# A change to a kernel

A Trainium2 kernel in Tile. Each change is traced through the code before it is run; then its result is given, and at the end why.

## The inputs

From the reference program:

~~~python
D_MODEL = 1024
BATCH = 1
SEQ = 1024
DEPTH = 1
CHUNK = 64
Q_BLOCK = 128
SB_HEADS = 8
SB_HEAD_DIM = 64
SB_WIDTH = SB_HEADS * SB_HEAD_DIM
GLA_HEADS = 4
GLA_KEY_WIDTH = D_MODEL // 2
GLA_VALUE_WIDTH = D_MODEL
GLA_DK = GLA_KEY_WIDTH // GLA_HEADS
GLA_DV = GLA_VALUE_WIDTH // GLA_HEADS
GLA_GATE_RANK = 16
GLA_GATE_TAU = 16.0
D_FF = 4 * D_MODEL
EPS = 1e-6
SPLIT_SIZES = (SB_WIDTH, SB_WIDTH, SB_WIDTH,
               GLA_KEY_WIDTH, GLA_KEY_WIDTH, GLA_VALUE_WIDTH, GLA_VALUE_WIDTH, GLA_GATE_RANK,
               D_MODEL, D_MODEL)
D_IN = 3 * SB_WIDTH + 2 * GLA_KEY_WIDTH + 2 * GLA_VALUE_WIDTH + GLA_GATE_RANK + 2 * D_MODEL
kernel_name = 'hybrid_stickbreak_gla_sqrelu_block'
_drawn_inputs = setup_inputs
def setup_inputs(seed: int = 0) -> dict:
    key = jax.random.key(seed)
    ks = jax.random.split(key, 16)
    f32 = jnp.float32
    def w(k, shape, fan_in):
        return jax.random.normal(k, shape, f32) * (fan_in ** -0.5)
    def gain(k, shape):
        return 1.0 + 0.02 * jax.random.normal(k, shape, f32)
    return {
        'x': jax.random.normal(ks[0], (BATCH, SEQ, D_MODEL), f32),
        'norm_mix': gain(ks[1], (DEPTH, D_MODEL)),
        'w_in': w(ks[2], (DEPTH, D_MODEL, D_IN), D_MODEL),
        'w_gate_up': w(ks[3], (DEPTH, GLA_GATE_RANK, GLA_KEY_WIDTH), GLA_GATE_RANK),
        'b_gate_up': 0.1 * jax.random.normal(ks[4], (DEPTH, GLA_KEY_WIDTH), f32),
        'gla_norm': gain(ks[5], (DEPTH, GLA_DV)),
        'w_proj_sb': w(ks[6], (DEPTH, SB_WIDTH, D_MODEL), SB_WIDTH),
        'w_proj_gla': w(ks[7], (DEPTH, GLA_VALUE_WIDTH, D_MODEL), GLA_VALUE_WIDTH),
        'w_out': w(ks[8], (DEPTH, D_MODEL, D_MODEL), D_MODEL),
        'norm_mlp': gain(ks[9], (DEPTH, D_MODEL)),
        'w_ff1': w(ks[10], (DEPTH, D_MODEL, D_FF), D_MODEL),
        'w_ff2': w(ks[11], (DEPTH, D_FF, D_MODEL), D_FF),
        'norm_final': gain(ks[12], (D_MODEL,)),
    }
def setup_inputs(seed=0):
    import zlib
    import numpy as np
    out = dict(_drawn_inputs(seed))
    spreads = {}
    factors = {'norm_mix': 3.29,
     'b_gate_up': 3.939,
     'gla_norm': 8.0,
     'norm_mlp': 10.855,
     'norm_final': 8.254}
    for name, (base, spread) in spreads.items():
        noise = np.random.default_rng([zlib.crc32(name.encode()), seed]).standard_normal(out[name].shape)
        drawn = base * np.exp(spread * noise) if base else spread * noise
        out[name] = __import__('jax').numpy.asarray(drawn.astype(out[name].dtype))
    for name, factor in factors.items():
        out[name] = (out[name] * factor).astype(out[name].dtype)
    return out
~~~

## The kernel

This version passes the check below. Parts that the changes do not touch are left out, as marked.

~~~python
from contextlib import ExitStack
import concourse.bass as bass
import concourse.tile as tile
from concourse import mybir
from concourse.masks import make_identity
from concourse._compat import with_exitstack
F32 = mybir.dt.float32
F32R = mybir.dt.float32r
I32 = mybir.dt.int32
AF = mybir.ActivationFunctionType
ALU = mybir.AluOpType
PSUM = bass.MemoryType.PSUM
DRAM = bass.MemoryType.DRAM
P = 128
T = 1024
D = 1024
NT = T // P
KT = D // P
HALF = 512
FF = 4096
NF = FF // P
EPS = 1e-6
SB_PAIRS = 4
SB_D = 64
G_HEADS = 4
DV = 256
RANK = 16
TAU = 16.0
LEVELS = (64, 32, 16, 8, 4, 2)
GLA_FILL = (1, 1, 0, 1, 1, 0, 1, 3)
VG_AHEAD = 1
VG_START = 2
MASK_AFTER = 4
WG_AFTER = 2
SB_GATES = (1, 2, 1)
SB_FILL = ((1, 1, 1, 1, 2, 2, 2, 2), (0, 1, 2, 1, 1, 1, 1, 1), (0, 1, 1, 1, 1, 1, 0, 1), (0, 2, 1, 2, 2, 1, 1, 1))
SBQ, SBK, SBV = 0, 512, 1024
GQ, GK, GV, GO, GL = 1536, 2048, 2560, 3584, 4608
GATE_A, GATE_B = 4624, 5648
@with_exitstack
def hybrid_block_kernel(ctx, tc, x, norm_mix, w_in, w_gate_up, b_gate_up, gla_norm, w_proj_sb, w_proj_gla,
                        w_out, norm_mlp, w_ff1, w_ff2, norm_final, out):
    nc = tc.nc
    x, out = x[0], out[0]
    w_in, w_gate_up, w_proj_sb, w_proj_gla = w_in[0], w_gate_up[0], w_proj_sb[0], w_proj_gla[0]
    w_out, w_ff1, w_ff2 = w_out[0], w_ff1[0], w_ff2[0]
    const = ctx.enter_context(tc.tile_pool(name="const", bufs=1))
    wp = ctx.enter_context(tc.tile_pool(name="wp", bufs=2))
    dram = ctx.enter_context(tc.tile_pool(name="dram", bufs=1, space=DRAM))
    small = ctx.enter_context(tc.tile_pool(name="small", bufs=4))
    nc.scalar.preload_act_table_set("natural_log_exp_and_others")
    ident = const.tile([P, P], F32, name="ident")
    make_identity(nc, ident)
    mhalf = const.tile([P, 1], F32, name="mhalf")
    nc.vector.memset(mhalf, -0.5)
    one = const.tile([P, 1], F32, name="one")
    nc.vector.memset(one, 1.0)
    mix_b = dram.tile([KT, P, T], F32, name="mix_b")
    gate_a = dram.tile([KT, P, T], F32, name="gate_a")
    gate_b = dram.tile([KT, P, T], F32, name="gate_b")
    o_gla = dram.tile([KT, P, T], F32, name="o_gla")
    o_sb = [dram.tile([P, T], F32, name=f"o_sb{p}") for p in range(SB_PAIRS)]
    x2_d = [dram.tile([P, D], F32, name=f"x2_d{tt}") for tt in range(NT)]
    def split_sb(hi, lo, src, hi_eng, lo_eng=nc.vector):
        if hi_eng is nc.scalar:
            nc.scalar.copy(out=hi, in_=src)
        else:
            hi_eng.tensor_copy(out=hi, in_=src)
        lo_eng.tensor_tensor(out=lo, in0=src, in1=hi.bitcast(F32), op=ALU.subtract)
    def load_w(shape, pieces, pool=None, tag="w", lo_eng=nc.vector, bufs=2):
        pool = pool or wp
        raw = wp.tile(shape, F32, tag="raw", name="raw", bufs=2)
        for dst, src in pieces(raw):
            nc.sync.dma_start(out=dst, in_=src)
        hi = pool.tile(shape, F32R, tag=tag + "hi", name="whi", bufs=bufs)
        lo = pool.tile(shape, F32R, tag=tag + "lo", name="wlo", bufs=bufs)
        split_sb(hi, lo, raw, nc.scalar, lo_eng)
        return hi, lo
    def load_cols(w, c0, nk=KT):
        return load_w([P, nk, P], lambda r: [(r, w[:, c0:c0 + P].rearrange("(k p) c -> p k c", p=P))])
    def load_nat(w, c0, pool=None, tag="w", lo_eng=nc.vector):
        return [load_w([P, 4, DV], lambda r: [(r, w[kh * 512:(kh + 1) * 512, c0:c0 + DV].rearrange("(k p) c -> p k c", p=P))],
                       pool=pool, tag=tag, lo_eng=lo_eng)
                for kh in range(2)]
    rstd_ins = []
    def rstd_of(ss, n):
        ms = small.tile([P, 1], F32, tag="ms", name="ms")
        if n == 1:
            nc.vector.tensor_scalar(out=ms, in0=ss, scalar1=EPS, scalar2=None, op0=ALU.add)
        else:
            nc.vector.scalar_tensor_tensor(out=ms, in0=ss[:, 0:1], scalar=EPS, in1=ss[:, 1:2], op0=ALU.add, op1=ALU.add)
        r = small.tile([P, 1], F32, tag="rstd", name="rstd")
        rstd_ins.append(nc.gpsimd.tensor_tensor(out=r, in0=ms, in1=mhalf, op=ALU.pow).ins)
        return r
    def square_sum(out, in_, ss, n):
        return nc.scalar.activation(out=out, in_=in_, func=AF.Square, scale=float(n) ** -0.5, accum_out=ss).ins
    def mm3(ps, sh, sl, mh, ml, first, last):
        nc.tensor.matmul(ps, lhsT=sh, rhs=mh, start=first, stop=False)
        nc.tensor.matmul(ps, lhsT=sh, rhs=ml, start=False, stop=False)
        nc.tensor.matmul(ps, lhsT=sl, rhs=mh, start=False, stop=last)
    big = ctx.enter_context(tc.tile_pool(name="big", bufs=1))
    def big_tiles(shape, name):
        return [tuple(big.tile(shape, F32R, tag=f"big_{t}{i}", name=f"{name}_{t}{i}") for t in ("hi", "lo")) for i in range(2)]
    ht = big_tiles([P, KT, HALF], "ht")
    ps_fill = ctx.enter_context(tc.tile_pool(name="ps_fill", bufs=2, space=PSUM))
    ps_stack = ExitStack()
    ps = ps_stack.enter_context(tc.tile_pool(name="ps", bufs=1, space=PSUM))
    def bank(shape, tag, bufs=1, name="bank"):
        return ps.tile(shape, F32, tag=tag, name=name, bufs=bufs)
    def transpose_hl(src, dst, tags, bufs=1):
        for kg in range(2):
            pt = (ps_fill if tags[kg] == "fill" else ps).tile([P, 4, P], F32, tag=tags[kg], name="pt", bufs=bufs)
            for j in range(4):
                nc.tensor.transpose(pt[:, j, :], src[kg][:, j * P:(j + 1) * P], ident)
            hi, lo = dst(kg)
            nc.scalar.copy(out=hi, in_=pt)
            nc.vector.tensor_tensor(out=lo, in0=pt, in1=hi.bitcast(F32), op=ALU.subtract)
    def proj_t(w, half):
        whi, wlo = w
        acc = ps_fill.tile([P, HALF], F32, tag="fill", name="mmt")
        hh, hl = ht[half]
        for k in range(KT):
            mm3(acc, whi[:, k, :], wlo[:, k, :], hh[:, k, :], hl[:, k, :], k == 0, k == KT - 1)
        return acc
    def proj_n(w, tt, n, ring="mm"):
        if ring == "fill":
            acc = ps_fill.tile([P, n], F32, tag="fill", name="mmn")
        else:
            acc = bank([P, n], "mm", 2, "mmn")
        sl = slice(tt % 4 * P, (tt % 4 + 1) * P)
        hh, hl = ht[tt // 4]
        per = KT // len(w)
        for k in range(KT):
            whi, wlo = w[k // per]
            mm3(acc, hh[:, k, sl], hl[:, k, sl], whi[:, k % per, :], wlo[:, k % per, :], k == 0, k == KT - 1)
        return acc
    stage = ctx.enter_context(tc.tile_pool(name="stage", bufs=2))
    fillers = []
    def fill(n=1):
        for _ in range(min(n, len(fillers))):
            fillers.pop(0)()
    def queue_unit(load, halves):
        w = []
        def half_unit(i):
            if not w:
                w.append(load())
            halves(w[0], i)
        for i in range(2):
            fillers.append(lambda i=i: half_unit(i))
    def queue_gate(c0, dst):
        def halves(w, half):
            acc = proj_t(w, half)
            raw = stage.tile([P, HALF], F32, tag="gate", name="gate", bufs=2)
            nc.scalar.copy(out=raw, in_=acc)
            nc.sync.dma_start(out=dst[:, half * HALF:(half + 1) * HALF], in_=raw)
        queue_unit(lambda: load_cols(w_in, c0), halves)
    gates = [(GATE_B + ct * P, gate_b[ct]) for ct in range(KT)] + [(GATE_A + ct * P, gate_a[ct]) for ct in range(KT)]
    gla_stack = ExitStack()
    gc = gla_stack.enter_context(tc.tile_pool(name="gc", bufs=1))
    gw = gla_stack.enter_context(tc.tile_pool(name="gw", bufs=1))
    NLEV = 7
    glow = gc.tile([96, T], F32R, name="glow")
    nc.gpsimd.memset(glow.bitcast(F32), 0.0)
    g_mix = []
    x_tiles = []
    norm_ins = dict(act=[], dve=[])
    def load_x(tt):
        halves = []
        for j in range(2):
            xt = gw.tile([P, HALF], F32, tag="lev", name="xt", bufs=NLEV)
            queue = nc.scalar if tt == 0 and j == 1 else nc.sync
            queue.dma_start(out=xt, in_=x[tt * P:(tt + 1) * P, j * HALF:(j + 1) * HALF])
            halves.append(xt)
        x_tiles.append(halves)
    def norm_in(tt):
        halves = x_tiles[tt]
        ss = small.tile([P, 2], F32, tag="ss2", name="ss2")
        for j in range(2):
            junk = gw.tile([P, HALF], F32, tag="tmp", name="junk", bufs=2)
            ins = square_sum(junk, halves[j], ss[:, j:j + 1], D)
        norm_ins["act"].append(ins)
        r = rstd_of(ss, 2)
        for j in range(2):
            ins = nc.vector.scalar_tensor_tensor(out=halves[j], in0=halves[j], scalar=r, in1=g_mix[j], op0=ALU.mult, op1=ALU.mult)
        norm_ins["dve"].append(ins.ins)
        sl = slice(tt % 4 * P, (tt % 4 + 1) * P)
        hh, hl = ht[tt // 4]
        transpose_hl(halves, lambda kg: (hh[:, kg * 4:kg * 4 + 4, sl], hl[:, kg * 4:kg * 4 + 4, sl]),
                     (("sc", "tr"), ("st", "o"))[tt % 2])
    def load_vo(h, j, lo_eng=nc.vector):
        def pieces(r):
            rows = slice(2 * j * P, 2 * (j + 1) * P)
            return [(r[:, :, i * DV:(i + 1) * DV], w_in[rows, c0 + h * DV:c0 + (h + 1) * DV].rearrange("(k p) c -> p k c", p=P))
                    for i, c0 in enumerate((GV, GO))]
        return load_w([P, 2, 2 * DV], pieces, pool=gw, tag="wvo", lo_eng=lo_eng, bufs=4)
    load_x(0)
    ones_row = gw.tile([1, P], F32, tag="ktl", name="ones_row", bufs=1)
    nc.vector.memset(ones_row, 1.0)
    for j, tag in enumerate(("qhh", "qhl")):
        g_raw = gw.tile([1, HALF], F32, tag=tag, name="g_raw", bufs=1)
        nc.scalar.dma_start(out=g_raw, in_=norm_mix[:, j * HALF:(j + 1) * HALF])
        pg = bank([P, HALF], "mm", 2, "pg")
        nc.tensor.matmul(pg, lhsT=ones_row, rhs=g_raw, start=True, stop=True)
        g = gw.tile([P, HALF], F32, tag="cs", name="g_mix", bufs=2)
        nc.vector.tensor_copy(out=g, in_=pg)
        g_mix.append(g)
    load_x(1)
    norm_in(0)
    load_x(2)
    vo = [load_vo(0, j, (nc.vector, nc.vector)[j]) for j in range(2)]
    for tt in range(1, NT):
        if tt + 2 < NT:
            load_x(tt + 2)
        norm_in(tt)
        if tt in (1, 2):
            vo.append(load_vo(0, tt + 1, nc.gpsimd))
    with tc.issue_after(norm_ins["act"][WG_AFTER]):
        bias_g = gc.tile([P, G_HEADS], F32, name="bias_g")
        nc.scalar.dma_start(out=bias_g, in_=b_gate_up[0].rearrange("(h p) -> p h", p=P))
        gain = gc.tile([P, 2], F32, name="gain")
        nc.scalar.dma_start(out=gain, in_=gla_norm[0].rearrange("(j p) -> p j", p=P))
        wg_raw = gw.tile([96, 512], F32, tag="lev", name="wg_raw", bufs=NLEV)
        nc.gpsimd.memset(wg_raw, 0.0)
        for b0 in (0, 32, 64):
            nc.scalar.dma_start(out=wg_raw[b0:b0 + RANK, :], in_=w_gate_up)
    with tc.issue_after(norm_ins["dve"][WG_AFTER]):
        wg = gc.tile([96, 512], F32R, name="wg")
# ... lines 228 to 230 left out
    with tc.issue_after(rstd_ins[MASK_AFTER]):
        for H in (32, 16, 8, 4, 2, 1):
            nb = 64 // H
            mf = gw.tile([P, nb, H], F32, tag="on", name="mf", bufs=2)
# ... lines 235 to 239 left out
            mi = gc.tile([P, nb, H], I32, name=f"mask{H}")
            nc.vector.tensor_copy(out=mi, in_=mf)
            masks[H] = mi
        ones = gc.tile([P, P], F32R, name="ones")
        nc.gpsimd.memset(ones.bitcast(F32), 1.0)
    keep = gc.tile([P, 4, P], F32, name="keep")
    nc.gpsimd.memset(keep, 1.0)
    nc.gpsimd.memset(keep[:, :, 0:1], 0.0)
    wl_raw = gw.tile([P, KT, RANK], F32, tag="on", name="wl_raw", bufs=2)
    nc.scalar.dma_start(out=wl_raw, in_=w_in[:, GL:GL + RANK].rearrange("(k p) c -> p k c", p=P))
    wl = gw.tile([P, KT, 48], F32R, tag="lev", name="wl", bufs=NLEV)
    nc.gpsimd.memset(wl.bitcast(F32), 0.0)
    split_sb(wl[:, :, 0:RANK], wl[:, :, 32:48], wl_raw, nc.vector)
    def queue_gla_qk(h):
        res = [[None, None], [None, None]]
        def q_half(w, half):
            q1 = gw.tile([P, 4, 192], F32, tag="q1", name="q1", bufs=2)
            acc = proj_t(w, half)
            nc.scalar.mul(out=q1[:, :, 64:192], in_=acc.rearrange("p (c t) -> p c t", t=P), mul=float(P) ** -0.5)
            res[half][0] = q1
        def k_half(w, half):
            kT = gw.tile([P, 4, P], F32, tag="kT", name="kT", bufs=2)
            acc = proj_t(w, half)
            nc.scalar.copy(out=flat(kT), in_=acc)
            res[half][1] = kT
        n = len(fillers)
        queue_unit(lambda: load_cols(w_in, GQ + h * P), q_half)
        queue_unit(lambda: load_cols(w_in, GK + h * P), k_half)
        fillers[n:n + 4] = [fillers[n + i] for i in (0, 2, 1, 3)]
        return res
    def flat(ap):
        return ap.rearrange("p c t -> p (c t)")
    def gla_pre(h, half, q1, kT):
        qv = q1[:, :, 64:192]
        cs = gw.tile([P, 4, P], F32, tag="cs", name="cs", bufs=2)
# ... lines 275 to 277 left out
        ab = gw.tile([P, HALF], F32, tag="tmp", name="ab", bufs=2)
# ... lines 279 to 281 left out
        la = gw.tile([P, HALF], F32, tag="la", name="la", bufs=1)
# ... lines 283 to 285 left out
        def fac(out, in_):
            nc.scalar.activation(out=out, in_=in_, func=AF.Exp, scale=1.0 / TAU)
# ... lines 288 to 292 left out
        e0 = gw.tile([P, 4, P], F32, tag="tmp", name="e0", bufs=2)
        fac(e0, cs)
        dec = gw.tile([P, 4], F32, tag="dec", name="dec", bufs=2)
        nc.vector.tensor_copy(out=dec, in_=e0[:, :, P - 1])
        nc.vector.tensor_tensor(out=e0, in0=e0, in1=qv, op=ALU.mult)
        qh_hi = gw.tile([P, 4, P], F32R, tag="qhh", name="qh_hi", bufs=1)
        qh_lo = gw.tile([P, 4, P], F32R, tag="qhl", name="qh_lo", bufs=1)
        split_sb(qh_hi, qh_lo, e0, nc.scalar)
        kh = gw.tile([P, 4, P], F32, tag="tmp", name="kh", bufs=2)
# ... lines 302 to 304 left out
        kt_hi = gw.tile([P, 4, P], F32R, tag="kth", name="kt_hi", bufs=1)
        kt_lo = gw.tile([P, 4, P], F32R, tag="ktl", name="kt_lo", bufs=1)
# ... lines 307 to 312 left out
        for H in LEVELS:
            L = gw.tile([P, 4, P], F32, tag="lev", name=f"lev{H}", bufs=NLEV)
            def blk(ap):
                return ap.rearrange("p c (b two i) -> p c b two i", two=2, i=H)
            def side(ap, r):
                return blk(ap)[:, :, :, r, :]
            def merged(ap, r):
                return flat(ap).rearrange("p (b two i) -> p b two i", two=2, i=H)[:, :, r, :]
# ... lines 321 to 328 left out
        near_hi = gw.tile([P, 4, 192], F32R, tag="nrh", name="near_hi", bufs=1)
        near_lo = gw.tile([P, 4, 192], F32R, tag="nrl", name="near_lo", bufs=1)
# ... lines 331 to 333 left out
    def gla_vg(c, w):
        both = proj_n(w, c, 2 * DV)
        acc, psg = both[:, 0:DV], both[:, DV:2 * DV]
        v_hi = gw.tile([P, DV], F32R, tag="vhi", name="v_hi", bufs=3)
        v_lo = gw.tile([P, DV], F32R, tag="vlo", name="v_lo", bufs=3)
        nc.scalar.copy(out=v_hi, in_=acc)
        nc.vector.tensor_tensor(out=v_lo, in0=acc, in1=v_hi.bitcast(F32), op=ALU.subtract)
        sg = gw.tile([P, DV], F32, tag="silu", name="sg", bufs=3)
# ... lines 342 to 348 left out
    def gla_core(h, c, pre, vg):
# ... lines 350 to 362 left out
        sT = gw.tile([P, P], F32, tag="sT", name="sT", bufs=2)
# ... lines 364 to 369 left out
        s_hi = gw.tile([P, P], F32R, tag="shi", name="s_hi", bufs=2)
        s_lo = gw.tile([P, P], F32R, tag="slo", name="s_lo", bufs=2)
# ... lines 372 to 377 left out
        if c < NT - 1:
            mm3(pk, kt_hi[:, j, :], kt_lo[:, j, :], v_hi, v_lo, True, True)
            sn = gw.tile([P, DV], F32, tag="state", name="sn", bufs=2)
# ... lines 381 to 385 left out
            n_hi = gw.tile([P, DV], F32R, tag="sthi", name="n_hi", bufs=2)
            n_lo = gw.tile([P, DV], F32R, tag="stlo", name="n_lo", bufs=2)
            split_sb(n_hi, n_lo, sn, nc.scalar)
            carry["state"] = (sn, n_hi, n_lo)
        on = gw.tile([P, DV], F32, tag="on", name="on", bufs=2)
        ss = small.tile([P, 1], F32, tag="ss", name="ss")
# ... lines 392 to 399 left out
        if c % 2 == 1:
            ot = gw.tile([P, 2, 256], F32, tag="ot", name="ot", bufs=2)
# ... lines 402 to 406 left out
    qk = queue_gla_qk(0)
    vgs = [gla_vg(c, vo) for c in range(VG_START)]
    fill(2)
    for half in range(2):
        sl = slice(half * HALF, (half + 1) * HALF)
        acc = bank([P, HALF], "mm", 2, "pgl")
        for k in range(KT):
            nc.tensor.matmul(acc[0:48, :], lhsT=wl[:, k, :], rhs=ht[half][0][:, k, :], start=k == 0, stop=False)
            nc.tensor.matmul(acc[0:48, :], lhsT=wl[:, k, :], rhs=ht[half][1][:, k, :], start=False, stop=k == KT - 1)
        gl = gw.tile([P, HALF], F32, tag="la", name="gl", bufs=1)
        nc.scalar.copy(out=gl[0:RANK, :], in_=acc[32:48, :])
        nc.vector.tensor_tensor(out=gl[0:RANK, :], in0=acc[0:RANK, :], in1=gl[0:RANK, :], op=ALU.add)
        nc.scalar.copy(out=glow[0:RANK, sl], in_=gl[0:RANK, :])
        nc.scalar.copy(out=glow[32:32 + RANK, sl], in_=gl[0:RANK, :])
        nc.vector.tensor_tensor(out=glow[64:64 + RANK, sl], in0=gl[0:RANK, :], in1=glow[0:RANK, sl].bitcast(F32),
                                op=ALU.subtract)
    pre = gla_pre(0, 0, *qk[0])
    fill(2)
    n_gate = 0
    n_vg = VG_START
    for h in range(G_HEADS):
        nxt = None
        if h + 1 < G_HEADS:
            nxt = queue_gla_qk(h + 1)
        while len(fillers) < sum(GLA_FILL):
            queue_gate(*gates[n_gate])
            n_gate += 1
        pre1 = None
        for c in range(NT):
            gla_core(h, c, pre if c < 4 else pre1, vgs.pop(0))
            while n_vg < min(h * NT + c + 1 + VG_AHEAD, G_HEADS * NT):
                if n_vg % NT == 0:
                    vo = [load_vo(n_vg // NT, j) for j in range(4)]
                vgs.append(gla_vg(n_vg % NT, vo))
                n_vg += 1
            fill(GLA_FILL[c])
            if c == 1:
                pre1 = gla_pre(h, 1, *qk[1])
            if c == 5 and nxt:
                pre_n = gla_pre(h + 1, 0, *nxt[0])
        if nxt:
            qk, pre = nxt, pre_n
    fill(len(fillers))
    gla_stack.close()
    ps_stack.close()
    sb_stack = ExitStack()
    sp = sb_stack.enter_context(tc.tile_pool(name="sp", bufs=1))
    ps = sb_stack.enter_context(tc.tile_pool(name="ps_sb", bufs=1, space=PSUM))
    rows = (slice(0, 64), slice(64, 128))
    def queue_sb_values(res):
        w = []
        SPARE = ("qs0", "qs1", "ks0", "ks1", "kl0", "kl1")
        def load(j):
            if j == 0:
                return load_w([P, 2, 2 * DV], lambda r: [(r, sb_value_rows(j))])
            raw = wp.tile([P, 2, 2 * DV], F32, tag="raw", name="raw", bufs=2)
            nc.sync.dma_start(out=raw, in_=sb_value_rows(j))
            hi = sp.tile([P, 2, 2 * DV], F32R, tag=SPARE[j - 1], name="whi", bufs=2)
            lo = sp.tile([P, 2, 2 * DV], F32R, tag=SPARE[j + 2], name="wlo", bufs=2)
            split_sb(hi, lo, raw, nc.scalar)
            return hi, lo
        def sb_value_rows(j):
            return w_in[2 * j * P:2 * (j + 1) * P, SBV:SBV + 2 * DV].rearrange("(k p) c -> p k c", p=P)
        def value(tt):
            if not w:
                w.extend(load(j) for j in range(4))
            acc = proj_n(w, tt, 2 * DV, "fill")
            v2 = sp.tile([P, 8, 2, SB_D], F32R, tag="v2", name="v2", bufs=8)
            src = acc.rearrange("p (h d) -> p h d", d=SB_D)
            nc.scalar.copy(out=v2[:, :, 0, :], in_=src)
            nc.vector.tensor_tensor(out=v2[:, :, 1, :], in0=src, in1=v2[:, :, 0, :].bitcast(F32), op=ALU.subtract)
            res.append(v2)
        return [lambda tt=tt: value(tt) for tt in range(NT)]
    def queue_sb_qk(p):
        qs, ks, kl = [], [], []
        def q_half(w, half):
            if not qs:
                qs.extend(sp.tile([P, T], F32R, tag=f"qs{e}", name="qs", bufs=2) for e in range(2))
            sl = slice(half * HALF, (half + 1) * HALF)
            acc = proj_t(w, half)
            for e in range(2):
                me, other = rows[e], rows[1 - e]
                nc.scalar.copy(out=qs[e][me, sl], in_=acc[me, :])
                nc.vector.tensor_tensor(out=qs[e][other, sl], in0=acc[me, :], in1=qs[e][me, sl].bitcast(F32),
                                        op=ALU.subtract)
        def k_half(w, half):
            if not ks:
                ks.extend(sp.tile([P, T], F32R, tag=f"ks{e}", name="ks", bufs=2) for e in range(2))
                kl.extend(sp.tile([P, T], F32R, tag=f"kl{e}", name="kl", bufs=2) for e in range(2))
                for e in range(2):
                    nc.gpsimd.memset(kl[e][rows[1 - e], :].bitcast(F32), 0.0)
            sl = slice(half * HALF, (half + 1) * HALF)
            acc = proj_t(w, half)
            for e in range(2):
                me, other = rows[e], rows[1 - e]
                nc.scalar.copy(out=ks[e][me, sl], in_=acc[me, :])
                nc.scalar.copy(out=ks[e][other, sl], in_=acc[me, :])
                nc.vector.tensor_tensor(out=kl[e][me, sl], in0=acc[me, :], in1=ks[e][me, sl].bitcast(F32),
                                        op=ALU.subtract)
        queue_unit(lambda: load_cols(w_in, SBQ + p * P), q_half)
        queue_unit(lambda: load_cols(w_in, SBK + p * P), k_half)
        return qs, ks, kl
    o_raw = [None]
    def sb_step(p, tp, e, qk, vs):
        qs, ks, kl = qk
        po = bank([P, 256], "o", 2, "poa")
        if e == 0:
            o_raw[0] = sp.tile([P, 256], F32, tag="oraw", name="oraw", bufs=2)
        oraw = o_raw[0]
        ws = []
        for i in range(2):
            ti = 2 * tp + i
            n = (ti + 1) * P
            width = T - (1 - i) * P
            beta = sp.tile([P, width], F32, tag=f"beta{i}", name="beta", bufs=2)
            fail = sp.tile([P, width], F32, tag=f"fail{i}", name="fail", bufs=1)
            tsl = slice(ti * P, (ti + 1) * P)
            for s0 in range(0, n, HALF):
                m = min(HALF, n - s0)
                pz = bank([P, HALF], "sc", 2, "pz")
                nc.tensor.matmul(pz[:, :m], lhsT=qs[e][:, tsl], rhs=ks[e][:, s0:s0 + m], start=True, stop=False)
                nc.tensor.matmul(pz[:, :m], lhsT=qs[e][:, tsl], rhs=kl[e][:, s0:s0 + m], start=False, stop=True)
                nc.scalar.activation(out=beta[:, s0:s0 + m], in_=pz[:, :m], func=AF.Sigmoid, scale=SB_D ** -0.5)
                nc.scalar.activation(out=fail[:, s0:s0 + m], in_=pz[:, :m], func=AF.Sigmoid, scale=-(SB_D ** -0.5))
            dsl = slice(ti * P, n)
            nc.gpsimd.affine_select(out=beta[:, dsl], in_=beta[:, dsl], pattern=[[-1, P]], compare_op=ALU.is_gt,
                                    fill=0.0, base=0, channel_multiplier=1)
            nc.gpsimd.affine_select(out=fail[:, dsl], in_=fail[:, dsl], pattern=[[-1, P]], compare_op=ALU.is_gt,
                                    fill=1.0, base=0, channel_multiplier=1)
            nc.vector.tensor_tensor_scan(out=fail[:, 1:n][:, ::-1], data0=fail[:, 1:n][:, ::-1],
                                         data1=fail[:, 1:n][:, ::-1], initial=1.0, op0=ALU.mult, op1=ALU.bypass)
            nc.vector.tensor_tensor(out=beta[:, 0:n - 1], in0=beta[:, 0:n - 1], in1=fail[:, 1:n], op=ALU.mult)
            ws.append(beta)
        nblk = 2 * tp + 2
        for j0 in range(0, nblk, 2):
            pt = bank([P, 2, 2, P], "tr", 2, "ptw")
            w_hi = sp.tile([P, 2, 2, P], F32R, tag="w_hi", name="w_hi", bufs=2)
            w_lo = sp.tile([P, 2, 2, P], F32R, tag="w_lo", name="w_lo", bufs=2)
            last = j0 + 2 == nblk
            todo = [(jj, i) for jj in range(2) for i in range(2) if not (j0 + jj == 2 * tp + 1 and i == 0)]
            for jj, i in todo:
                nc.tensor.transpose(pt[:, jj, i, :], ws[i][:, (j0 + jj) * P:(j0 + jj + 1) * P], ident)
            parts = [(0, slice(0, 2)), (1, slice(1, 2))] if last else [(slice(0, 2), slice(0, 2))]
            for a, b in parts:
                nc.scalar.copy(out=w_hi[:, a, b, :], in_=pt[:, a, b, :])
                nc.vector.tensor_tensor(out=w_lo[:, a, b, :], in0=pt[:, a, b, :], in1=w_hi[:, a, b, :].bitcast(F32),
                                        op=ALU.subtract)
            for jj in range(2):
                j = j0 + jj
                hd = 2 * p + e
                vst = vs[j][:, hd].rearrange("p a d -> p (a d)")
                b = 1 if j == 2 * tp + 1 else 0
                dst = po[:, b * P:]
                nc.tensor.matmul(dst, lhsT=vst, rhs=w_hi[:, jj, b:, :].rearrange("p a t -> p (a t)"),
                                 start=j == 0, stop=False)
                nc.tensor.matmul(dst, lhsT=vst, rhs=w_lo[:, jj, b:, :].rearrange("p a t -> p (a t)"),
                                 start=False, stop=j == nblk - 1)
        me, other = rows[e], rows[1 - e]
        nc.scalar.copy(out=oraw[me, :], in_=po[other, :])
        nc.vector.tensor_tensor(out=oraw[me, :], in0=po[me, :], in1=oraw[me, :], op=ALU.add)
        if e == 1:
            nc.sync.dma_start(out=o_sb[p][:, tp * 256:(tp + 1) * 256], in_=oraw)
    def sb_core(p, qk, vs, n_must):
        order = range(NT // 2) if p == 0 else reversed(range(NT // 2))
        steps = [(tp, e) for tp in order for e in range(2)]
        given = 0
        for (tp, e), n in zip(steps, SB_FILL[p]):
            sb_step(p, tp, e, qk, vs)
            fill(n)
            given += n
        fill(n_must - given)
    vals = []
    qk = queue_sb_qk(0)
    fillers.extend(queue_sb_values(vals))
    fill(6)
    values = fillers[:]
    left = gates[n_gate:]
    for p in range(SB_PAIRS - 1):
        tail = fillers[:] if p else []
        fillers[:] = values if p == 0 else []
        nxt = queue_sb_qk(p + 1)
        n_must = len(fillers)
        fillers.extend(tail)
        for _ in range(min(SB_GATES[p], len(left) - 2)):
            queue_gate(*left.pop(0))
        sb_core(p, qk, vals, n_must)
        qk = nxt
    n = len(fillers)
    while left:
        queue_gate(*left.pop(0))
    late = fillers[:n] + [f for i in range(2) for f in fillers[n + i::2]]
    bt = []
    def load_b(half):
        bt.append(tuple(big.tile([P, KT, HALF], F32R, tag=f"big_{t}{half}", name=f"bt_{t}{half}") for t in ("hi", "lo")))
        for k in range(0, KT, 2):
            raw = wp.tile([P, 2, HALF], F32, tag="raw", name="raw", bufs=2)
            nc.sync.dma_start(out=raw, in_=o_gla[k:k + 2, :, half * HALF:(half + 1) * HALF].rearrange("k p t -> p k t"))
            split_sb(bt[half][0][:, k:k + 2, :], bt[half][1][:, k:k + 2, :], raw, nc.scalar)
    def queue_b(ct):
        def halves(w, half):
            if len(bt) <= half:
                load_b(half)
            sl = slice(half * HALF, (half + 1) * HALF)
            sg = stage.tile([P, HALF], F32, tag="gate", name="sg", bufs=2)
            nc.sync.dma_start(out=sg, in_=gate_b[ct][:, sl])
            nc.scalar.activation(out=sg, in_=sg, func=AF.Sigmoid)
            acc = ps_fill.tile([P, HALF], F32, tag="fill", name="pb")
            bh, bl = bt[half]
            for k in range(KT):
                mm3(acc, w[0][:, k, :], w[1][:, k, :], bh[:, k, :], bl[:, k, :], k == 0, k == KT - 1)
            nc.vector.tensor_tensor(out=sg, in0=acc, in1=sg, op=ALU.mult)
            nc.sync.dma_start(out=mix_b[ct][:, sl], in_=sg)
        queue_unit(lambda: load_cols(w_proj_gla, ct * P), halves)
    fillers.clear()
    for ct in range(KT):
        queue_b(ct)
    for i in range(0, len(fillers), 4):
        fillers[i:i + 4] = [fillers[i + j] for j in (0, 2, 1, 3)]
    fillers[:0] = late
    sb_core(SB_PAIRS - 1, qk, vals, 0)
    sb_stack.close()
    xlow = ctx.enter_context(tc.tile_pool(name="xlow", bufs=1))
    ps = ctx.enter_context(tc.tile_pool(name="ps2", bufs=1, space=PSUM))
    wo_stack = ExitStack()
    wo_pool = wo_stack.enter_context(tc.tile_pool(name="wo_pool", bufs=1, side="right"))
    wo = []
    def load_wo(pool, k):
        raw = wp.tile([P, D], F32, tag="raw", name="raw", bufs=2)
        load = nc.sync.dma_start(out=raw, in_=w_out[k * P:(k + 1) * P, :]).ins
        hi, lo = (pool.tile([P, D], F32R, name=f"wo_{t}{k}") for t in ("hi", "lo"))
        split_sb(hi, lo, raw, nc.scalar)
        wo.append((hi, lo))
        return load
    mixt = big_tiles([P, 4, KT, P], "mixt")
    with tc.tile_pool(name="ap", bufs=1) as ap:
        oa_hi = ap.tile([P, SB_PAIRS, T], F32R, name="oa_hi")
        oa_lo = ap.tile([P, SB_PAIRS, T], F32R, name="oa_lo")
        for k in range(SB_PAIRS):
            fill(len(fillers) - 2 if k == 0 else 1)
            raw = wp.tile([P, T], F32, tag="raw", name="raw", bufs=2)
            nc.sync.dma_start(out=raw, in_=o_sb[k])
            split_sb(oa_hi[:, k, :], oa_lo[:, k, :], raw, nc.scalar)
        fill(len(fillers))
        for ct in range(KT):
            if 1 < ct < 6:
                load_wo(wo_pool, ct - 2)
            whi, wlo = load_cols(w_proj_sb, ct * P, nk=4)
            for half in range(2):
                sl = slice(half * HALF, (half + 1) * HALF)
                ma = ap.tile([P, HALF], F32, tag="ma", name="ma", bufs=3)
                mb = ap.tile([P, HALF], F32, tag="mb", name="mb", bufs=3)
                nc.sync.dma_start(out=ma, in_=gate_a[ct][:, sl])
                nc.scalar.activation(out=ma, in_=ma, func=AF.Sigmoid)
                nc.sync.dma_start(out=mb, in_=mix_b[ct][:, sl])
                acc = bank([P, HALF], "mm", 4, "pa")
                for k in range(SB_PAIRS):
                    mm3(acc, whi[:, k, :], wlo[:, k, :], oa_hi[:, k, sl], oa_lo[:, k, sl], k == 0, k == SB_PAIRS - 1)
                nc.vector.tensor_tensor(out=ma, in0=acc, in1=ma, op=ALU.mult)
                nc.vector.tensor_tensor(out=ma, in0=ma, in1=mb, op=ALU.add)
                hi, lo = (m[:, :, ct, :] for m in mixt[half])
                m3 = ma.rearrange("p (a t) -> p a t", t=P)
                split_sb(hi, lo, m3, nc.scalar)
    x2 = []
    col_halves = (slice(0, HALF), slice(HALF, D))
    c_lo, c_hi = col_halves
    def load_x2(tt):
        x2.append(xlow.tile([P, D], F32, tag=f"x{tt % 4}", name=f"x2_{tt}"))
        return nc.sync.dma_start(out=x2[tt], in_=x[tt * P:(tt + 1) * P, :])
    def load_g(src):
        g = []
        for sl in col_halves:
            g.append(stage.tile([P, HALF], F32, tag="gate", name="g_row", bufs=2))
            nc.sync.dma_start(out=g[-1], in_=src[sl].partition_broadcast(P))
        return g
    def add(out, in0, in1, eng=nc.vector):
        eng.tensor_tensor(out=out, in0=in0, in1=in1, op=ALU.add)
    def sub(out, in0, in1, eng=nc.vector):
        eng.tensor_tensor(out=out, in0=in0, in1=in1, op=ALU.subtract)
    def bank4(n, name):
        pool = ps_fill if n % 2 else ps
        return pool.tile([P, HALF], F32, tag="fill" if n % 2 else "tr", name=name, bufs=2)
    fp = ctx.enter_context(tc.tile_pool(name="fp", bufs=1))
    hp_stack = ExitStack()
    hp = hp_stack.enter_context(tc.tile_pool(name="hp", bufs=1))
    def fp_half(tag, bufs=2):
        return fp.tile([P, HALF], F32, tag=tag, name=tag, bufs=bufs)
    def norm_tiles(tt):
        if tt >= 6:
            hn = xlow.tile([P, D], F32, tag=f"x{tt - 6}", name="hn_low")
            return [hn[:, sl] for sl in col_halves]
        if tt in (2, 3):
            return [fp_half("a21"), fp_half("s1")]
        hn = hp.tile([P, D], F32, tag="hn", name="hn", bufs=4)
        return [hn[:, sl] for sl in col_halves]
    wo_pool = wo_stack.enter_context(tc.tile_pool(name="wo_pool2", bufs=1, side="right"))
    for k in range(4, KT):
        last_load = load_wo(wo_pool, k)
    with tc.issue_after(last_load):
        for tt in range(4):
            load_x2(tt)
        g_mlp = load_g(norm_mlp[0])
    hns = []
    parts = []
    for t2 in range(NT // 2):
        accs = []
        todo = [(tt, ch) for tt in (2 * t2, 2 * t2 + 1) for ch in range(2)]
        for tt, ch in todo:
            accs.append(bank([P, HALF], "mm", 4, "pw"))
        order = [(k, i) for k in range(KT) for i in range(4)] if t2 == 0 else [(k, i) for i in range(4) for k in range(KT)]
        for k, i in order:
            tt, ch = todo[i]
            mh, ml = mixt[tt // 4]
            sl = col_halves[ch]
            mm3(accs[i], mh[:, tt % 4, k, :], ml[:, tt % 4, k, :], wo[k][0][:, sl], wo[k][1][:, sl], k == 0, k == KT - 1)
        for tt in (2 * t2, 2 * t2 + 1):
            sums = small.tile([P, 2], F32, tag="ss2", name="sums")
            hn = norm_tiles(tt)
            for ch, sl in enumerate(col_halves):
                acc = accs[(tt % 2) * 2 + ch]
                add(x2[tt][:, sl], acc, x2[tt][:, sl])
                last_square = square_sum(hn[ch], x2[tt][:, sl], sums[:, ch:ch + 1], D)
            last_store = nc.sync.dma_start(out=x2_d[tt], in_=x2[tt]).ins
            if tt == 4:
                hold = (last_square, last_store)
            r = rstd_of(sums, 2)
            for ch, sl in enumerate(col_halves):
                nc.vector.scalar_tensor_tensor(out=hn[ch], in0=x2[tt][:, sl], scalar=r, in1=g_mlp[ch],
                                               op0=ALU.mult, op1=ALU.mult)
            hns.append(hn)
            if tt < 4:
                load_x2(tt + 4)
        if t2 == 1:
            ha, hb = (big.tile([P, 4, KT, P], F32R, tag=f"big_{t}0", name=f"h2t_{t}") for t in ("hi", "lo"))
            for tt in range(4):
                transpose_hl(hns[tt],
                             lambda kg: (ha[:, tt, kg * 4:kg * 4 + 4, :], hb[:, tt, kg * 4:kg * 4 + 4, :]), ("tr", "fill"), 2)
        for tt in range(2 * t2, 2 * t2 + 2):
            if tt < 4:
                continue
            h0, h1 = hns[tt - 4], hns[tt]
            st = hp.tile([P, HALF], F32, tag="st", name="st", bufs=2) if tt < 6 else fp_half("s2")
            sub(h0[0], h0[0], h1[0])
            sub(st, h1[1], h0[0])
            add(h1[0], h1[0], h1[1])
            sub(h0[1], h0[1], st)
            parts.append((st, h0[0], h1[0], h1[1], h0[1]))
    wo_stack.close()
    sop_stack = ExitStack()
    sop = sop_stack.enter_context(tc.tile_pool(name="sop", bufs=1, side="right"))
    sbig = [big.tile([P, 2, 4, 4, P], F32R, tag=f"big_{t}1", name=f"s_{t}") for t in ("hi", "lo")]
    s_ops = [tuple(b[:, i] for b in sbig) for i in range(2)]
    s_ops += [tuple(sop.tile([P, 4, 4, P], F32R, name=f"s_{t}{i}") for t in ("hi", "lo")) for i in range(2, 5)]
    n_tr = 0
    def transpose_part(j, o):
        nonlocal n_tr
        pt = bank4(n_tr, "pt").rearrange("p (k c) -> p k c", c=P)
        n_tr += 1
        for k in range(4):
            nc.tensor.transpose(pt[:, k, :], parts[j][o][:, k * P:(k + 1) * P], ident)
        hi, lo = (t[:, j] for t in s_ops[o])
        nc.scalar.copy(out=hi, in_=pt)
        sub(lo, pt, hi.bitcast(F32))
    def op_k(o):
        if o == "A11":
            return lambda k: (ha[:, :, k, :], hb[:, :, k, :])
        if o == "A12":
            return lambda k: (ha[:, :, 4 + k, :], hb[:, :, 4 + k, :])
        return lambda k: tuple(t[:, :, k, :] for t in s_ops[("S2", "S3", "S1", "A22", "S4").index(o)])
    n_pr = 0
    def product_steps(w, o):
        acc = bank([P, HALF], "mm", 4, "pq")
        mv = op_k(o)
        for k in range(4):
            (wh, wl_), (mh, ml) = (t[:, k, :] for t in w), mv(k)
            for i, (st_, mv_) in enumerate(((wh, mh), (wh, ml), (wl_, mh))):
                nc.tensor.matmul(acc, lhsT=st_, rhs=mv_, start=k == 0 and i == 0, stop=k == 3 and i == 2)
                yield acc
    def product(w, o):
        nonlocal n_pr, n_tr
        if n_pr % 2:
            acc = bank4(n_tr, "pq")
# ... lines 788 to 798 left out
    def ring(shape, dtype, kind):
        i = kind == "raw"
        pool = pools2[n_st[i] % len(pools2)]
        if kind != "whi":
            n_st[i] += 1
        return pool.tile(shape, dtype, tag=kind, name=kind, bufs=2)
    def pair(srcs):
        whi = ring([P, 2, 4, P], F32R, "whi")
        wlo = ring([P, 2, 4, P], F32R, "wlo")
        if srcs[0].shape[1] == 2:
            split_sb(whi, wlo, srcs[0], nc.scalar)
        else:
            for i, src in enumerate(srcs):
                split_sb(whi[:, i], wlo[:, i], src, nc.scalar)
        return [(whi[:, i], wlo[:, i]) for i in range(2)]
    aops = {o: dram.tile([NF // 2, P, HALF], F32, name=f"aop_{o}") for o in ("A11", "A12", "A22", "S1", "S2", "S3", "S4")}
    n_low = 0
    def low_tile(shape, name):
        nonlocal n_low
        n_low += 1
        return xlow.tile(shape, F32, tag=f"x{(n_low + 1) % 4}", name=name)
    def ff1_first(g, w):
        c = low_tile([P, 2, HALF], "c11")
        nc.scalar.copy(out=c[:, 1], in_=product(w[0], "A11"))
        add(c[:, 0], product(w[1], "A12"), c[:, 1])
        return c
    lead = []
    def lead_weights(g):
        raw = wp.tile([P, 2, 4, P], F32, tag="raw", name="raw", bufs=2)
        nc.sync.dma_start(out=raw, in_=w_ff1[:, g * 2 * P:(g * 2 + 1) * P].rearrange("(h k p) c -> p h k c", p=P, h=2))
        return pair((raw,))
# ... lines 830 to 842 left out
    def temp(tag, shape=(P, HALF)):
        return sop.tile(list(shape), F32, tag=tag, name=tag)
    def ff1_prep(g):
        raw = []
# ... lines 847 to 861 left out
    def ff1(g, w1, wt, tb, b22):
        def relu_sq(c):
            nc.vector.scalar_tensor_tensor(out=c, in0=c, scalar=0.0, in1=c, op0=ALU.max, op1=ALU.mult)
        def store(o, c):
            nc.sync.dma_start(out=aops[o][g], in_=c)
# ... lines 867 to 881 left out
        else:
            a12, a22 = (stage.tile([P, HALF], F32, tag="gate", name="c2", bufs=2) for _ in range(2))
# ... lines 884 to 904 left out
    LEAD = 4
    with tc.issue_after(hold[0]), tc.issue_after(hold[1]):
        steps = lead_steps()
        with tc.manual_schedule(engines={mybir.EngineType.PE}):
            for n in range(20):
                if n == 10:
                    hp_stack.close()
                    pools2.append(ctx.enter_context(tc.tile_pool(name="s2", bufs=1)))
# ... lines 913 to 922 left out
    r3_stack = ctx.enter_context(tc.tile_pool(name="r3", bufs=1, side="right"))
    xf = ctx.enter_context(tc.tile_pool(name="xf", bufs=1))
    def resident(name, pool, tags):
        return [pool.tile([P, 8, HALF], F32, tag=t, name=f"{name}{i}") for i, t in enumerate(tags)]
    def load_b(out, kk, dd, k):
        f = 2 * k + kk
        nc.sync.dma_start(out=out, in_=w_ff2[f * P:(f + 1) * P, col_halves[dd]])
    NK = NF // 2
    TAIL = 3
    n_ring = 0
    def product2(n, o, b_of, tail=False):
        nonlocal n_ring
        accs = [bank([P, HALF], "mm", 4, "pp") if n % 2 == 0 else bank4(i, "pp") for i in range(4)]
        held = []
        for k in range(NK):
            pool = pools2[n_ring % 2]
            n_ring += 1
            raw = pool.tile([P, 2, HALF], F32, tag="raw", name="raw", bufs=2)
# ... lines 941 to 943 left out
            hi = pool.tile([P, 2, HALF], F32R, tag="whi", name="whi", bufs=2)
            lo = pool.tile([P, 2, HALF], F32R, tag="wlo", name="wlo", bufs=2)
# ... lines 946 to 961 left out
    def streamed(kk, dd):
        return lambda k, raw: load_b(raw, kk, dd, k)
# ... lines 964 to 966 left out
    def at(r, k):
        return r[k // 8][:, k % 8]
    def b11(k, raw):
        load_b(at(r1, k), 0, 0, k)
        return at(r1, k)
    def t1(k, raw):
        load_b(at(r2, k), 0, 1, k)
        sub(at(r1, k), at(r2, k), at(r1, k))
        return at(r1, k)
    def t2(k, raw):
        load_b(at(r3, k), 1, 1, k)
        sub(at(r1, k), at(r3, k), at(r1, k))
        return at(r1, k)
    def t3(k, raw):
        sub(at(r2, k), at(r3, k), at(r2, k))
        return at(r2, k)
    def t4(k, raw):
        load_b(raw, 1, 0, k)
        sub(at(r1, k), raw, at(r1, k))
        return at(r1, k)
    u = [fp_half(t) for t in ("a21", "s1") for _ in range(2)]
    v = xf.tile([P, 4, HALF], F32, name="v")
    xh = xf.tile([P, 4, D], F32, name="x3_0")
    x3 = [xh[:, i] for i in range(4)]
    def load_x3(tt):
        nc.sync.dma_start(out=x3[tt], in_=x2_d[tt])
    def b11x(k, raw):
        if k % 4 == 3:
            load_x3(k // 4)
        return b11(k, raw)
    def t3x(k, raw):
        if k % 4 == 0:
            tt = 4 + k // 4
            x3.append(low_tile([P, D], f"x3_{tt}"))
            load_x3(tt)
        return t3(k, raw)
# ... lines 1003 to 1025 left out
    def finish(tt, acc, ch):
        xt = x3[tt]
        tsl = slice(tt * P, (tt + 1) * P)
        sums = small.tile([P, 2], F32, tag="ss2", name="sums")
# ... lines 1030 to 1046 left out
_INS = ['x', 'norm_mix', 'w_in', 'w_gate_up', 'b_gate_up', 'gla_norm', 'w_proj_sb', 'w_proj_gla', 'w_out',
        'norm_mlp', 'w_ff1', 'w_ff2', 'norm_final']
_OUTS = [((1, 1024, 1024), 'float32')]
def kernel(**inputs):
# ... lines 1051 to 1057 left out
    for name in _INS:
        a = _np.ascontiguousarray(inputs[name])
        arrays[f"in_{name}_dram"] = a
        args.append(nc.dram_tensor(f"in_{name}_dram", a.shape, _mybir.dt.from_np(a.dtype), kind="ExternalInput").ap())
    for i, (shape, dtype) in enumerate(_OUTS):
        dt = _mybir.dt.from_np(_np.dtype(dtype))
        args.append(nc.dram_tensor(f"out_{i}_dram", shape, dt, kind="ExternalOutput").ap())
# ... lines 1065 to 1069 left out
~~~

## The check

Each version is built for the chip and then run in the instruction-level simulator with its race detector on. The run must end, and the outputs must be finite and agree with the reference within bounds. A version can fail by a data race, a semaphore race, a deadlock, NaN or inf, wrong values, a read of memory that it has not written, or a refusal by the build. The simulator fills memory that was never written with NaN and refuses most reads of bytes that still belong to an earlier tile. Tile gives a tile its slot at its first write; tiles of one tag take their slots in the order in which the code first writes them, while other ready work may be reordered; a deadlock over slots is found when the kernel is built.

## Change 1, to the kernel above

~~~diff
--- before.py
+++ after.py
@@ -32,8 +32,8 @@
 VG_START = 2
 MASK_AFTER = 4
 WG_AFTER = 2
-SB_GATES = (1, 2, 1)
-SB_FILL = ((1, 1, 1, 1, 2, 2, 2, 2), (0, 1, 2, 1, 1, 1, 1, 1), (0, 1, 1, 1, 1, 1, 0, 1), (0, 2, 1, 2, 2, 1, 1, 1))
+SB_GATES = (0, 1, 1)
+SB_FILL = ((1, 1, 1, 1, 2, 1, 1, 2), (0, 1, 1, 1, 1, 1, 0, 1), (0, 1, 1, 1, 1, 1, 0, 1), (0, 2, 2, 2, 3, 1, 1, 1))
 SBQ, SBK, SBV = 0, 512, 1024
 GQ, GK, GV, GO, GL = 1536, 2048, 2560, 3584, 4608
 GATE_A, GATE_B = 4624, 5648
@@ -594,6 +594,7 @@
     n = len(fillers)
     while left:
         queue_gate(*left.pop(0))
+    n = len(fillers) - 4
     late = fillers[:n] + [f for i in range(2) for f in fillers[n + i::2]]
     bt = []
     def load_b(half):
~~~

### Trace

1. The diff, hunk by hunk.
- `SB_GATES` (1, 2, 1) becomes (0, 1, 1): fewer gate units are queued in the pair loop, so `left` keeps more for the `while left` loop.
- `SB_FILL` rows 0, 1 and 3 change: row sums go from 12, 8, 6, 10 to 10, 6, 6, 12. This touches `fillers`, the tags `fill`, `whi`, `wlo`, `raw`, `gate` and `big_*`.
- `n = len(fillers) - 4` is added before `late`, so only the last four fillers are interleaved.

2. How many gates does the GLA loop take? `sum(GLA_FILL)` is 9 and the list is empty after the two `fill(2)`.
- h=0: 4 fillers, three gates give 10, one left.
- h=1: 1+4=5, two gates give 9, none left.
- h=2: 4, three gates give 10, one left.
- h=3: 1, four gates give 9.

So `n_gate` is 12, and `left` is `gate_a[4..7]`. Every `gate_b` is written before `queue_b` reads it.

3. Pair loop, old constants. `fill(6)` takes 4 qk halves and 2 values, so `values` holds 6.
- p=0: `n_must` 10, min(1, 2)=1 gate, 12 filled, none left.
- p=1: `n_must` 4, min(2, 1)=1 gate, 6 fillers, all run.
- p=2: min(1, 0)=0 gates, none left.

Then n=0, two gates give 4 fillers, and `late` is A0, B0, A1, B1.

4. Pair loop, new constants.
- p=0: 10 fillers, no gate, row sum 10, all run, `fill(0)` follows.
- p=1: 4 + min(1, 2)=1 gate gives 6 fillers, row sum 6, all run; `left` is 3. The closing `fill(4-6)` has an empty range.
- p=2: 4 + min(1, 1)=1 gate gives 6, row sum 6, all run; `left` is 2.

Each next pair's qs/ks/kl is complete before its `sb_core`.

5. Are the values ready in p=0? `sb_step` reads `vs[j]` for j < 2tp+2. Cumulative fills after steps 0..7 are 1, 2, 3, 4, 6, 7, 8, 10, on top of 2 values.
- Step 2 (tp=1) needs 4 values and has 2+2.
- Step 4 (tp=2) needs 6 and has 2+4.
- Step 6 (tp=3) needs 8; all six queued values have run after step 4.

The first five entries of row 0 keep this timing.

6. Does the later q/k of pair 1 collide with the spare tags? `SPARE` puts value weights in `qs0, qs1, ks0, ks1, kl0, kl1` with bufs=2, beside pair 0's tiles. Pair 1's tiles need the weight slots, whose last reader is value(7), written after step 4. The q halves follow after steps 5 and 6, and both k halves after step 7, so the release precedes the need. Value chunk 0 holds one `whi`/`wlo` slot until value(7) as well; the q load takes the other.

7. The new `n`. Before the `while`, `fillers` is empty; two gates make 4, so n = 4-4 = 0. `late` is again A0, B0, A1, B1, for `gate_a[6]` and `gate_a[7]`. Two weights are live at once against `bufs=2` of `whi`/`wlo`, which fits. Had more than two gates been interleaved, a third weight would wait on a later reader; the count is exactly two.

8. Do the `ht` readers finish before `load_b` takes `big_*`? The list for p=3 is A0 B0 A1 B1, then per ct pair (c0,h0), (c1,h0), (c0,h1), (c1,h1): 20 fillers. `load_b(0)` comes at item 5 and needs `big_*0`, last read by B0. `load_b(1)` comes at item 7 and needs `big_*1`, last read by B1. `fillers[:0] = late` puts all `ht` readers first, whatever the fill counts.

9. Row 3 gives cumulative 0, 2, 4, 6, 9, 10, 11, 12, leaving 8 fillers at a group boundary. In the `ap` block, k=0 runs `fill(8-2)`=6, k=1 and k=2 run one each, and k=3 finds none. At items 5 and 6 the weights of c0 and c1 need the slots of A and B, whose last readers A1 and B1 are items 3 and 4. The `raw` tiles of `o_sb[k]` are split at once and hold no slot across a filler. Each `gate` tile of `queue_gate` and `queue_b` is written, read and stored inside one filler.

10. Reads of DRAM. `gate_a[4]` is written in p=1, `gate_a[5]` in p=2, and `gate_a[6..7]` in p=3, all before the `ma` loads in program order. All 16 `queue_b` halves run by `fill(len(fillers))`, ahead of `dma_start(out=mb, in_=mix_b[ct][:, sl])`. No operand, shape or pool size changes. The elided bodies do not hold the filler counts.

11. Weighing. The change moves whole filler units among the SB steps and the `ap` block, and every unit still runs once. The riskiest point is the interleave of two gate weights with the reuse of `big_*` by `load_b`; `n = len(fillers) - 4` evaluates to 0 and `fillers[:0] = late` closes it. The forecast is a pass.

Verdict before the run: it passes the check (chance of passing: 93 in 100).

### Result

The version passed the check. It also gave the right result on a Trainium2 chip.

## Why change 1 passed

A near version deadlocked:

~~~text
DeadlockException: Deadlock detected!
Tile raw_8283 (needed by I-8284, InstDMACopy from kernel.py::74) is waiting for a slot of tag 'raw' (without tag= or offset=, a tile's tag is its name) of pool 'wp' (bufs=2); all of that tag's slots are held by raw_7966, raw_8000.
Tile whi_7968 (needed by I-7970, InstTensorCopy from kernel.py::66) is waiting for a slot of tag 'whi' (without tag= or offset=, a tile's tag is its name) of pool 'wp' (bufs=2); all of that tag's slots are held by whi_7820, whi_7854.
[cut]
~~~

From that version to this one:

~~~diff
--- before.py
+++ after.py
@@ -595,4 +595,5 @@
     while left:
         queue_gate(*left.pop(0))
+    n = len(fillers) - 4
     late = fillers[:n] + [f for i in range(2) for f in fillers[n + i::2]]
     bt = []
~~~

`GLA_FILL` sums to 8, so the GLA loop takes 2+2+2+4 = 10 gates and `left` starts with six. The new `SB_GATES` (0, 1, 1) remove two, so `while left` queues four gate units A to D, 8 fillers.

The deciding rule: the code gives `whi`/`wlo` `bufs=2`, a unit's weights stay held until its second half runs, and tiles of one tag are first written in code order, as the check states.

Without the added line, `n = len(fillers)` is 0 and `late` is A0 B0 C0 D0 A1 B1 C1 D1. C0 needs a third `whi` slot; A1 would free one, but its `fill` tile comes after C0's. This matches the near version's message: `whi_7968` waits while `whi_7820` and `whi_7854` (likely A and B) hold both slots. `raw_7966` and `raw_8000` (likely C and D) then stay unsplit and block `raw_8283`. The build found this, so no program reached a chip.

With `n = len(fillers) - 4`, n is 4 and `late` is A0 A1 B0 B1 C0 D0 C1 D1: at most two weights are live. All eight `ht` readers still precede `load_b`. In the kernel before the change, `SB_GATES` (1, 2, 1) left only two gates, which kept the same interleave safe.

The trace in hindsight. The forecast was right, but it rested on a wrong count that made the added line look inert. Step 7's two-slot rule was the right test.
- Step 2: "is 9": 8; the heads take 2, 2, 2 and 4 gates with none left over, not 3, 2, 3 and 4; `n_gate` is 10, `left` is `gate_a[2..7]`.
- Step 3: "min(2, 1)=1", "min(1, 0)=0": 2 and 1 gates, so p=1 has 8 fillers and p=2 has 6. The bound in p=0 is min(1, 4), still one gate.
- Step 4: "`left` is 3", "is 2": 5, 4. The bounds are min(1, 4) and min(1, 3), still one gate each.
- Step 7: "n = 4-4 = 0": 8-4 = 4, four gates. `late` has eight items, not "again A0, B0, A1, B1"; only C and D are interleaved.
- Step 8: "20 fillers", "item 5", "item 7": 24, items 9 and 11. The last `ht` readers among the fillers are D0 and D1, not B0 and B1.
- Step 9: "leaving 8", "`fill(8-2)`=6": 12 left, `fill(10)`. The weights of c0 and c1 come at items 9 and 10 and need the slots of C and D, last read at items 7 and 8.
- Step 10: "`gate_a[4]` is written in p=1": `gate_a[2]`; p=2 writes `gate_a[3]`, p=3 `gate_a[4..7]`. Its "elided bodies" remark was a guess about left-out lines.
- Step 11: "evaluates to 0": 4.

To carry over. When a change alters how many queued two-half units reach an interleaving step, recount the queue from the constants, and check that the number of weight tiles live between a unit's first and second half never exceeds the tag's `bufs`. A count that does not match the passing kernel's own fill sums can signal a miscount.
